# A change to a kernel

A Trainium2 kernel in Tile. Each change is traced through the code before it is run; then its result is given, and at the end why.

## The inputs

From the reference program:

~~~python
D_MODEL = 2048
BATCH = 1
SEQ = 256
DEPTH = 1
DEC_BATCH = 8
DEC_SEQ = 4
PAST_LEN = 1024
PAGE_SIZE = 128
MIX_DIM = D_MODEL
CONV_DIM = MIX_DIM // 2
ATTN_DIM = MIX_DIM - CONV_DIM
HEAD_DIM = 128
N_HEADS = ATTN_DIM // HEAD_DIM
CONV_W = 3
D_FF = 256 * ((8 * D_MODEL // 3 + 255) // 256)
PLE_DIM = 256
Q_BLOCK = 128
N_IN = 3 * CONV_DIM + 3 * ATTN_DIM + N_HEADS
EPS = 1e-6
SCALE = HEAD_DIM ** -0.5
kernel_name = "hymba_fox_shortconv_macaron_step"
_drawn_inputs = setup_inputs
def setup_inputs(seed: int = 0) -> dict:
    key = jax.random.key(seed)
    ks = jax.random.split(key, 32)
    n_pages = PAST_LEN // PAGE_SIZE
    n_used = DEC_BATCH * n_pages
    n_pool = n_used + max(1, n_used // 4)
    nrm = jax.random.normal
    f32 = jnp.float32
    page_table = jax.random.permutation(ks[0], n_pool)[:n_used].reshape(DEC_BATCH, n_pages).astype(jnp.int32)
    def gain(k, n):
        return 1.0 + 0.05 * nrm(k, (DEPTH, n), f32)
    return {
        "x_prompt": nrm(ks[1], (BATCH, SEQ, D_MODEL), f32),
        "x_sample": nrm(ks[2], (DEC_BATCH, DEC_SEQ, D_MODEL), f32),
        "p_prompt": nrm(ks[3], (DEPTH, BATCH, SEQ, PLE_DIM), f32),
        "p_sample": nrm(ks[4], (DEPTH, DEC_BATCH, DEC_SEQ, PLE_DIM), f32),
        "cache_k": nrm(ks[5], (DEPTH, n_pool, PAGE_SIZE, N_HEADS, HEAD_DIM), f32),
        "cache_v": nrm(ks[6], (DEPTH, n_pool, PAGE_SIZE, N_HEADS, HEAD_DIM), f32),
        "cache_logf": jax.nn.log_sigmoid(2.0 + nrm(ks[7], (DEPTH, n_pool, PAGE_SIZE, N_HEADS), f32)),
        "state_conv": nrm(ks[8], (DEPTH, DEC_BATCH, CONV_W - 1, CONV_DIM), f32),
        "page_table": page_table,
        "norm_ffn1": gain(ks[9], D_MODEL),
        "w_ffn1_gate": nrm(ks[10], (DEPTH, D_MODEL, D_FF), f32) * D_MODEL ** -0.5,
        "w_ffn1_up": nrm(ks[11], (DEPTH, D_MODEL, D_FF), f32) * D_MODEL ** -0.5,
        "w_ffn1_down": nrm(ks[12], (DEPTH, D_FF, D_MODEL), f32) * D_FF ** -0.5,
        "norm_mix": gain(ks[13], D_MODEL),
        "w_in": nrm(ks[14], (DEPTH, D_MODEL, N_IN), f32) * D_MODEL ** -0.5,
        "b_f": 2.0 + 0.5 * nrm(ks[15], (DEPTH, N_HEADS), f32),
        "conv_w": nrm(ks[16], (DEPTH, CONV_W, CONV_DIM), f32) * CONV_W ** -0.5,
        "norm_conv_out": gain(ks[17], CONV_DIM),
        "norm_attn_out": gain(ks[18], ATTN_DIM),
        "w_out": nrm(ks[19], (DEPTH, MIX_DIM, D_MODEL), f32) * MIX_DIM ** -0.5,
        "norm_ffn2": gain(ks[20], D_MODEL),
        "w_ffn2_gate": nrm(ks[21], (DEPTH, D_MODEL, D_FF), f32) * D_MODEL ** -0.5,
        "w_ffn2_up": nrm(ks[22], (DEPTH, D_MODEL, D_FF), f32) * D_MODEL ** -0.5,
        "w_ffn2_down": nrm(ks[23], (DEPTH, D_FF, D_MODEL), f32) * D_FF ** -0.5,
        "norm_ple": gain(ks[24], D_MODEL),
        "w_ple_gate": nrm(ks[25], (DEPTH, D_MODEL, D_MODEL), f32) * D_MODEL ** -0.5,
        "w_ple_proj": nrm(ks[26], (DEPTH, PLE_DIM, D_MODEL), f32) * PLE_DIM ** -0.5,
        "norm_final": 1.0 + 0.05 * nrm(ks[27], (D_MODEL,), f32),
    }
def setup_inputs(seed=0):
    import zlib
    import numpy as np
    out = dict(_drawn_inputs(seed))
    spreads = {}
    factors = {'norm_ffn2': 4.126, 'norm_ple': 8.0}
    for name, (base, spread) in spreads.items():
        noise = np.random.default_rng([zlib.crc32(name.encode()), seed]).standard_normal(out[name].shape)
        drawn = base * np.exp(spread * noise) if base else spread * noise
        out[name] = __import__('jax').numpy.asarray(drawn.astype(out[name].dtype))
    for name, factor in factors.items():
        out[name] = (out[name] * factor).astype(out[name].dtype)
    return out
~~~

## The kernel

This version passes the check below. Parts that the changes do not touch are left out, as marked.

~~~python
from contextlib import ExitStack
import numpy as np
import concourse.bass as bass
import concourse.tile as tile
from concourse import mybir
F32 = mybir.dt.float32
F32R = mybir.dt.float32r
I32 = mybir.dt.int32
AF = mybir.ActivationFunctionType
ALU = mybir.AluOpType
AX = mybir.AxisListType
PSUM = bass.MemoryType.PSUM
DRAM = bass.MemoryType.DRAM
P = 128
D = 2048
KT = D // P
SEQ = 256
DB = 8
DT = 4
NS = DB * DT
NT = SEQ + NS
DFF = 5632
NH = 8
CB = 8
PAGES = 8
# ... lines 26 to 32 left out
CONST_COLS = {}
def constants():
    rows = np.arange(P)
    b, h, t = rows // 32, rows % 32 // 4, rows % 4
    parts = []
    def put(name, a):
# ... lines 39 to 41 left out
        at = sum(x.shape[1] for x in parts)
        CONST_COLS[name] = (a.shape[0], at, at + a.shape[1])
        parts.append(full)
    put("ident", np.eye(P))
    put("mean", np.full((P, P), 1.0 / D))
    put("meancol", np.full((P, 1), 1.0 / D))
    put("iota", rows[:, None])
    put("headmask", h[:, None] == np.arange(NH)[None])
    put("tri", np.where(np.arange(P)[None] <= rows[:, None], 0.0, NEG))
# ... lines 51 to 61 left out
def build(nc, tc, ctx, A, O):
    def pool(name, bufs=1, to=ctx, **k):
        return to.enter_context(tc.tile_pool(name=name, bufs=bufs, reuse_waits="tile", **k))
    v, s, g, pe, sy = nc.vector, nc.scalar, nc.gpsimd, nc.tensor, nc.sync
    cst = pool("cst")
    xp = pool("xp")
    rawp = pool("rawp", RAW)
    wsp = pool("wsp", HALVES)
    drp = pool("drp", space=DRAM)
    ps = pool("ps", 1, space=PSUM)
    def bank(tag, bufs):
# ... lines 73 to 100 stand in the diff
    bf = cst.tile([NH, 1], F32, name="bf")
    wf = cst.tile([P, KT, NH], F32, name="wf")
    pidx = cst.tile([64, 1], I32, name="pidx")
    ptb = cst.tile([P, 64], I32, name="ptb")
    idx = cst.tile([P, 64], I32, name="idx")
    def small_loads():
        g.dma_start(bf, A["b_f"].rearrange("(h o) -> h o", o=1))
        g.dma_start(wf, A["w_in"][:, 6144:6152].rearrange("(k p) c -> p k c", p=P))
        g.dma_start(pidx, A["page_table"].rearrange("b (g o) -> (b g) o", o=1))
        g.dma_start(ptb, A["page_table"].rearrange("b g -> (b g)").partition_broadcast(P))
        v.tensor_scalar(idx, ptb, float(P), const("iota"), ALU.mult, ALU.add)
    rs = cst.tile([P, NT], F32, name="rs")
    acc = cst.tile([P, NT], F32, name="acc")
    acc2 = cst.tile([P, NT], F32, name="acc2")
    nt0 = cst.tile([P, NT], F32, name="nt0")
    nt1 = cst.tile([P, NT], F32, name="nt1")
    def rsqrt(out, var, t0, t1, times=1.0):
        v.tensor_scalar(t0, var, times, EPS, ALU.mult, ALU.add)
        s.activation(t1, t0, AF.Sqrt)
# ... lines 120 to 124 left out
    def norm_scale(out, squares, width):
        m = ktbank()
        pe.matmul(m[:, :NT], const("mean"), squares, start=True, stop=True)
        rsqrt(out, m[:, :NT], nt0, nt1, float(D // width))
    def split(hi, lo, x, gcol):
        s.activation(hi, x, AF.Copy, scale=gcol)
        v.scalar_tensor_tensor(lo, x, gcol, hi.bitcast(F32), ALU.mult, ALU.subtract)
    X = {}
# ... lines 133 to 141 stand in the diff
        else:
            sq = work.tile([P, NT], F32, name="sq", tag="sq", bufs=2)
            s.activation(sq, h[:, k, :], AF.Square)
# ... lines 145 to 151 stand in the diff
            if it["kind"] == "w":
                t = rawp.tile([P, it["nk"], 256], F32, name="wraw", tag="raw")
                sy.dma_start(t, it["src"].rearrange("(k p) c -> p k c", p=P))
            else:
                t = rawp.tile([P, NH * P], F32, name="page", tag="raw")
                g.indirect_dma_start(out=t, out_offset=None, in_=it["src"],
                                     in_offset=bass.IndirectOffsetOnAxis(ap=idx[:, it["j"]:it["j"] + 1], axis=0))
            it["tile"] = t
            state["loaded"] += 1
    halves = []
    def split_upto(n):
        while state["split"] < min(n, len(halves)):
            it, j = halves[state["split"]]
# ... lines 165 to 167 left out
            hi = wsp.tile([P, 2, 256], F32R, name="whi", tag="whi")
            lo = wsp.tile([P, 2, 256], F32R, name="wlo", tag="wlo")
            s.activation(hi, x, AF.Copy)
            v.tensor_tensor(lo, x, hi.bitcast(F32), ALU.subtract)
            it["parts"][j] = (hi, lo)
            state["split"] += 1
    def weight(src, k0, nk, c0):
        return dict(kind="w", src=src[k0 * P:(k0 + nk) * P, c0:c0 + 256], nk=nk, parts={})
    def page(src, j):
        return dict(kind="p", src=src, j=j)
    def pair(src, c0, kts, act, evac, k_of=lambda k: k):
        st = {}
        out = []
        chunks = [kts[i:i + 4] for i in range(0, len(kts), 4)]
        for ci, ks in enumerate(chunks):
            it = weight(src, ks[0], len(ks), c0)
            def fn(ci=ci, ks=ks, it=it):
                if ci == 0:
# ... lines 186 to 192 stand in the diff
                        w = slice(b * P, b * P + P)
                        xh, xl = act(k_of(k))
                        f = ci == 0 and j == 0
                        l = last and j == len(ks) - 1
                        pe.matmul(o, hi[:, j % 2, w], xh, start=f, stop=False)
                        pe.matmul(o, hi[:, j % 2, w], xl, start=False, stop=False)
                        pe.matmul(o, lo[:, j % 2, w], xh, start=False, stop=l)
                    if last:
                        evac(b, o)
                state["halves_used"] += len(ks) // 2
            out.append(([it], fn))
        return out
    def run_steps():
        for its, _ in steps:
            items.extend(its)
            for it in its:
                if it["kind"] == "w":
                    halves.extend((it, j) for j in range(0, it["nk"], 2))
        for its, fn in steps:
            load_upto(state["used"] + RAW)
            fn()
# ... lines 214 to 219 stand in the diff
        npairs = DFF // 256
        groups = [range(0, 2)] + [range(p, p + 4) for p in range(2, npairs, 4)]
        H = {}
        for gi, grp in enumerate(groups):
            def start():
                H["hi"] = work().tile([P, 8, NT], F32R, name="hh", tag="hh", bufs=2)
                H["lo"] = work().tile([P, 8, NT], F32R, name="hl", tag="hl", bufs=2)
            do(start)
            for pi, pr in enumerate(grp):
                sg = {}
                def gate(b, o, sg=sg):
                    w = work()
                    t = w.tile([P, NT], F32, name="tg", tag="tg", bufs=2)
                    v.tensor_tensor(t, o, rs, ALU.mult)
                    u = w.tile([P, NT], F32, name="sg", tag="sg", bufs=2)
                    s.activation(u, t, AF.Silu)
                    r = w.tile([P, NT], F32, name="sr", tag="sr", bufs=3)
                    g.tensor_tensor(r, u, rs, ALU.mult)
                    sg[b] = r
                def up(b, o, sg=sg, pi=pi):
                    t = work().tile([P, NT], F32, name="hd", tag="hd", bufs=2)
                    v.tensor_tensor(t, o, sg[b], ALU.mult)
                    k = 2 * pi + b
                    s.activation(H["hi"][:, k, :], t, AF.Copy)
                    v.tensor_tensor(H["lo"][:, k, :], t, H["hi"][:, k, :].bitcast(F32), ALU.subtract)
                steps.extend(pair(wg, pr * 256, list(range(KT)), xact, gate))
                steps.extend(pair(wu, pr * 256, list(range(KT)), xact, up))
# ... lines 247 to 249 left out
            for ob in range(KT // 2):
                def down(b, o, ob=ob, lastg=lastg):
                    k = 2 * ob + b
                    v.scalar_tensor_tensor(h[:, k, :], o, 0.5, h[:, k, :], ALU.mult, ALU.add)
                    if lastg:
                        if k == 0:
                            new_x()
# ... lines 257 to 278 stand in the diff
            t = ktbank()
            pe.transpose(t[:, 0:P], xa[:, 0, w], ident)
# ... lines 281 to 300 stand in the diff
        s.activation(wfh, wf, AF.Copy)
        v.tensor_tensor(wfl, wf, wfh.bitcast(F32), ALU.subtract)
        wh = fp.tile([P, KT, P], F32R, name="wh")
# ... lines 304 to 309 stand in the diff
            pe.matmul(fps[:, :NT], wh[:, k, :], xh, start=k == 0, stop=False)
            pe.matmul(fps[:, :NT], wh[:, k, :], xl, start=False, stop=False)
            pe.matmul(fps[:, :NT], wl[:, k, :], xh, start=False, stop=k == KT - 1)
        def t8(name):
            return fp.tile([NH, NT], F32, name=name)
        z, a, e, u, L, m = (t8(n) for n in ("fz", "fa", "fe", "fu", "fL", "fm"))
        v.tensor_tensor(z, fps[:NH, :NT], rs[:NH, :], ALU.mult)
        v.tensor_scalar(z, z, bf, None, ALU.add)
        v.scalar_tensor_tensor(a, z, -1.0, z, ALU.mult, ALU.max)
        s.activation(e, a, AF.Exp, scale=-1.0)
# ... lines 320 to 329 left out
        FT = fp.tile([NH, SEQ], F32, name="FT")
        ones = fp.tile([64, SEQ], F32, name="ones64")
        v.memset(ones, 1.0)
        v.tensor_tensor_scan(FT, ones[:NH, :], lf[:, :SEQ], 0.0, ALU.mult, ALU.add)
        sy.dma_start(FP, FT)
        np_ = ktbank()
        nat = cst.tile([P, 40], F32, name="nat")
# ... lines 337 to 375 left out
        for gi in range(2):
# ... lines 377 to 384 left out
    def qk_evac(dst, base, scale, name):
        def fn(i):
            def evac(b, o):
                hh = 2 * i + b
                t = ttile(base + hh, F32, name)
                if scale is None:
                    v.tensor_tensor(t, o, rs, ALU.mult)
                else:
                    v.scalar_tensor_tensor(t, o, scale, rs, ALU.mult, ALU.mult)
                dst[hh] = t
            return evac
        return fn
    def natural(dst_prompt, dst_sample, src):
        t = ktbank()
        pe.transpose(t[:, 0:P], src[:, 0:P], ident)
        pe.transpose(t[:, P:2 * P], src[:, P:2 * P], ident)
        pe.transpose(t[:NS, 2 * P:3 * P], src[:, SEQ:], ident)
        v.tensor_copy(dst_prompt, t[:, :2 * P].rearrange("p (j c) -> p j c", c=P))
        v.tensor_copy(dst_sample, t[:NS, 2 * P:3 * P])
    def k_out(i):
        kp = W["kp"][0]
        kn = kp.tile([P, 2, 256], F32, name="kn", tag="kn", bufs=2)
        ks = kp.tile([NS, 256], F32, name="kns", tag="kns", bufs=2)
        for b in range(2):
            natural(kn[:, :, b * P:b * P + P], ks[:, b * P:b * P + P], k_[2 * i + b])
        c = slice(i * 256, i * 256 + 256)
        g.dma_start(O["k_prompt"][:, c].rearrange("(j p) c -> p j c", p=P), kn)
        g.dma_start(O["k_sample"][:, c], ks)
    def v_evac(i):
        def evac(b, o):
# ... lines 415 to 426 stand in the diff
        for b in range(4):
            t = W["tq"][0].tile([P, NH, 32], F32, name=f"qp{gi}{b}", tag=f"t{24 + 4 * gi + b}")
            g.memset(t, 0.0)
            M["qp"][gi, b] = t
        for hh in range(NH):
            for b in range(4):
                v.tensor_copy(M["qp"][gi, b][:, hh, 4 * hh:4 * hh + 4],
                              q[hh][:, SEQ + 16 * gi + 4 * b:SEQ + 16 * gi + 4 * b + 4])
    def fb_load(gi):
        t = W["mix"][0].tile([P, 9 * P], F32, name=f"Fb{gi}", tag="fb", bufs=1)
        g.dma_start(t[:, :PAGES * P], bass.AP(tensor=FS.tensor, offset=FS.offset + gi * 4 * NH * PAGES * P,
                                              ap=[[PAGES * P, 32], [0, 4], [1, PAGES * P]]))
        M["Fb"] = t
        M["s", gi] = W["mix"][0].tile([P, PAGES * P + NS], F32, name=f"s{gi}", tag="s", bufs=2)
    def k_round(gi, r):
# ... lines 442 to 448 stand in the diff
                kT = W["kp"][0].tile([P, 512], F32, name="kT", tag="kT", bufs=3)
                if hh % 2:
# ... lines 451 to 459 stand in the diff
    def new_scores(gi):
        sc = bank("sc", 1)
        for hh in range(NH):
            for b in range(4):
                pe.matmul(sc[32 * b:32 * b + 32, :NS], M["qp"][gi, b][:, hh, :], k_[hh][:, SEQ:],
                          start=hh == 0, stop=hh == NH - 1, tile_position=(0, 32 * b))
        v.scalar_tensor_tensor(M["s", gi][:, PAGES * P:], sc[:, :NS], M["Fq"][gi], M["newbias"][gi], ALU.add, ALU.add)
    def softmax(gi):
        mx = W["mix"][0]
        x = M["s", gi]
        nm = mx.tile([P, 1], F32, name=f"nm{gi}")
        sm = mx.tile([P, 1], F32, name=f"sm{gi}")
        v.tensor_reduce(nm, x, AX.X, ALU.max, negate=True)
        s.activation(x, x, AF.Exp, bias=nm, accum_out=sm)
        ri = mx.tile([P, 1], F32, name=f"ri{gi}")
        v.reciprocal(ri, sm)
        M["hm", gi] = mx.tile([P, NH], F32, name=f"hm{gi}")
        v.tensor_scalar(M["hm", gi], const("headmask"), ri, None, ALU.mult)
    def probs_t(gi):
        pt = W["mix"][0].tile([P, 9 * P], F32, name=f"PT{gi}", tag="fb", bufs=1)
        x = M["s", gi]
        for j in range(2):
            t = ktbank()
            for i in range(4):
                c = (4 * j + i) * P
                pe.transpose(t[:, i * P:i * P + P], x[:, c:c + P], ident)
            v.tensor_copy(pt[:, j * 512:j * 512 + 512], t)
        t = ktbank()
        pe.transpose(t[:NS, :P], x[:, PAGES * P:], ident)
        v.tensor_copy(pt[:NS, 8 * P:], t[:NS, :P])
        M["PT", gi] = pt
    def v_round(gi, r):
        its = [page(A["cache_v"], (4 * gi + b) * PAGES + r) for b in range(4)]
        def fn():
            if r == 0:
                probs_t(gi)
                M["va", gi] = [bank("va", 2), bank("va", 2)]
            for e in range(2):
                for b in range(4):
                    pe.matmul(M["va", gi][e][32 * b:32 * b + 32, :], M["PT", gi][:, r * P + 32 * b:r * P + 32 * b + 32],
                              its[b]["tile"][:, e * 512:e * 512 + 512], start=r == 0, stop=False, tile_position=(0, 32 * b))
            if r == PAGES - 1:
                sample_out(gi)
        return (its, fn)
    def sample_out(gi):
        mx = W["mix"][0]
        for e in range(2):
            for b in range(4):
                pe.matmul(M["va", gi][e][32 * b:32 * b + 32, :], M["PT", gi][:NS, 8 * P + 32 * b:8 * P + 32 * b + 32],
                          M["vs"][:, e * 512:e * 512 + 512], start=False, stop=True, tile_position=(0, 32 * b))
        o = mx.tile([P, P], F32, name="so", tag="so", bufs=2)
        for hh in range(NH):
            src = M["va", gi][hh // 4][:, hh % 4 * P:hh % 4 * P + P]
            m = M["hm", gi][:, hh:hh + 1]
            if hh == 0:
# ... lines 515 to 520 stand in the diff
                      t[:, :P].rearrange("p (b h t) -> p h b t", h=NH, t=DT))
        if gi == 1:
            for hh in range(NH):
                split(za[hh][0][:, SEQ:], za[hh][1][:, SEQ:], M["oS"][:, hh, :], gain("norm_attn_out", hh))
            sq = mx.tile([P, NH, NS], F32, name="sqS")
            s.activation(sq, M["oS"], AF.Square)
            v.tensor_reduce(acc[:, SEQ:], sq.rearrange("p h n -> p n h"), AX.X, ALU.add)
    def prompt_head(hh):
        w = W["vp"][0]
        bk = w.tile([P, SEQ], F32, name="bk", tag="bk", bufs=2)
        g.dma_start(bk, FP[hh, :].partition_broadcast(P))
        m = w.tile([P, 2, P], F32, name="pm", tag="pm", bufs=2)
        g.tensor_tensor(m[:, 0, :], const("tri"), bk[:, 0:P], ALU.subtract)
        g.tensor_tensor(m[:, 1, :], const("tri"), bk[:, P:], ALU.subtract)
        sp = ktbank()
# ... lines 536 to 541 stand in the diff
        v.scalar_tensor_tensor(x[:, 2 * P:], sp[:, 2 * P:3 * P], f1, m[:, 1, :], ALU.add, ALU.add)
        st = w.tile([P, 6], F32, name="pst", tag="pst", bufs=2)
        for j, c in enumerate((slice(0, P), slice(P, 3 * P))):
            v.tensor_reduce(st[:, j:j + 1], x[:, c], AX.X, ALU.max, negate=True)
            s.activation(x[:, c], x[:, c], AF.Exp, bias=st[:, j:j + 1], accum_out=st[:, 2 + j:3 + j])
# ... lines 547 to 557 stand in the diff
        pe.matmul(o[:, P:SEQ], M["vn"][:, 1, c], pT[:, SEQ:], start=False, stop=True)
        za[hh] = (ttile(hh, F32R, f"zah{hh}"), ttile(8 + hh, F32R, f"zal{hh}"))
        split(za[hh][0][:, :SEQ], za[hh][1][:, :SEQ], o[:, :SEQ], gain("norm_attn_out", hh))
        if hh == 0:
            s.activation(acc[:, :SEQ], o[:, :SEQ], AF.Square)
        else:
            sq = w.tile([P, NT], F32, name="sq", tag="sq", bufs=2)
            s.activation(sq[:, :SEQ], o[:, :SEQ], AF.Square)
            g.tensor_tensor(acc[:, :SEQ], acc[:, :SEQ], sq[:, :SEQ], ALU.add)
    def state_in():
        t = W["fp"][0].tile([16, CB * P], F32, name="stn")
        g.dma_start(t, A["state_conv"])
        b = ktbank()
        for i in range(CB):
            pe.transpose(b[:, 16 * i:16 * i + 16], t[:, i * P:i * P + P], ident[:16, :16])
        M["st"] = cst.tile([P, CB, DB, 2], F32, name="st")
        v.tensor_copy(M["st"].rearrange("p i b t -> p (i b t)"), b[:, :CB * 16])
    def conv_pair(i):
        u = {}
        def cevac(b, o):
            t = W["vp"][0].tile([P, NT], F32, name="tC", tag="tC", bufs=3)
            v.tensor_tensor(t, o, rs, ALU.mult)
            g.tensor_tensor(t, t, rs, ALU.mult)
            u["c", b] = t
        def hevac(b, o):
            w = W["vp"][0]
            i8 = 2 * i + b
            ue = w.tile([P, UE], F32, name="ue", tag="ue", bufs=3)
            us = ue[:, 2 + SEQ:].rearrange("p (b t) -> p b t", t=6)
            g.memset(ue[:, 0:2], 0.0)
            g.tensor_copy(us[:, :, 0:2], M["st"][:, i8])
            v.tensor_tensor(ue[:, 2:2 + SEQ], o[:, :SEQ], u["c", b][:, :SEQ], ALU.mult)
            v.tensor_tensor(us[:, :, 2:6], o[:, SEQ:].rearrange("p (b t) -> p b t", t=DT),
                            u["c", b][:, SEQ:].rearrange("p (b t) -> p b t", t=DT), ALU.mult)
            y = w.tile([P, UE - 2], F32, name="cy", tag="cy", bufs=3)
            s.activation(y, ue[:, 0:UE - 2], AF.Copy, scale=gain("conv_w", i8))
            v.scalar_tensor_tensor(y, ue[:, 1:UE - 1], gain("conv_w", 8 + i8), y, ALU.mult, ALU.add)
            v.scalar_tensor_tensor(y, ue[:, 2:UE], gain("conv_w", 16 + i8), y, ALU.mult, ALU.add)
            u["y", b] = y
# ... lines 597 to 602 stand in the diff
                u["n"] = w.tile([18, 256], F32, name="cn", tag="cn", bufs=1)
            v.tensor_copy(u["n"][:, b * P:b * P + P], t[:18, :P])
            if b == 1:
                c = slice(i * 256, i * 256 + 256)
                g.dma_start(O["conv_prompt"][:, c], u["n"][0:2, :])
                g.dma_start(O["conv_sample"][:, c], u["n"][2:18, :])
        def bevac(b, o):
            w = W["vp"][0]
            i8 = 2 * i + b
            t = w.tile([P, NT], F32, name="tB", tag="tB", bufs=3)
            v.tensor_tensor(t, o, rs, ALU.mult)
# ... lines 614 to 619 left out
            split(zc[i8][0], zc[i8][1], t, gain("norm_conv_out", i8))
            if i8 == 0:
                s.activation(acc2, t, AF.Square)
            else:
                sq = w.tile([P, NT], F32, name="sq", tag="sq", bufs=2)
                s.activation(sq, t, AF.Square)
                g.tensor_tensor(acc2, acc2, sq, ALU.add)
        ks = list(range(KT))
        return (pair(A["w_in"], 1024 + i * 256, ks, xact, cevac) + pair(A["w_in"], 2048 + i * 256, ks, xact, hevac)
                + pair(A["w_in"], i * 256, ks, xact, bevac))
# ... lines 630 to 637 stand in the diff
        mx = W["mix"][0]
        M["vn"] = mx.tile([P, 2, NH * P], F32, name="vn")
        M["vs"] = mx.tile([NS, NH * P], F32, name="vs")
        M["oS"] = mx.tile([P, NH, NS], F32, name="oS")
        opened("kp")
        qpad(0)
        qpad(1)
        fb_load(0)
    def between(fill, marks):
        for i, f in enumerate(fill + [None]):
            for m in marks.get(i, []):
                steps.append(m if isinstance(m, tuple) else ([], m))
            if f is not None:
                steps.append(f)
    ks = list(range(KT))
    win = A["w_in"]
    do(mix_start)
    qe = qk_evac(q, 0, SCALE, "q")
# ... lines 656 to 666 stand in the diff
    for i in range(4):
# ... lines 668 to 674 stand in the diff
        marks.setdefault(32 + 3 * r + 1, []).append(v_round(r // PAGES, r % PAGES))
    for hh in range(NH):
# ... lines 677 to 682 stand in the diff
            k = 2 * ob + b
            t = W["vp"][0].tile([P, NT], F32, name="tB", tag="tB", bufs=3)
            v.tensor_tensor(t, o, rs, ALU.mult)
            g.tensor_tensor(h[:, k, :], h[:, k, :], t, ALU.add)
        return evac
    def out_attn(ob):
        def evac(b, o):
            k = 2 * ob + b
            w = W["vp"][0]
            t = w.tile([P, NT], F32, name="tB", tag="tB", bufs=3)
            v.tensor_tensor(t, o, rsa, ALU.mult)
            v.tensor_tensor(h[:, k, :], h[:, k, :], t, ALU.add)
            if k == 0:
                new_x()
            make_x(k, "norm_ffn2", w)
        return evac
    for ob in range(KT // 2):
        steps.extend(pair(A["w_out"], ob * 256, list(range(8)), lambda k: zc[k], out_conv(ob)))
        if ob == 0:
            do(lambda: norm_scale(rsa, acc, CB * P))
# ... lines 703 to 709 stand in the diff
    do(mix_end)
    ffn(A["w_ffn2_gate"], A["w_ffn2_up"], A["w_ffn2_down"], "norm_ple", lambda: W["f2"][0])
    E = {}
    def ple_start():
        closed("f2")
        opened("pl")
        w = W["pl"][0]
        pa = w.tile([P, 2, PLE], F32, name="pa")
        pb = w.tile([NS, PLE], F32, name="pb")
        g.dma_start(pa, A["p_prompt"].rearrange("(j p) c -> p j c", p=P))
        g.dma_start(pb, A["p_sample"])
        E["hi"] = w.tile([P, 2, NT], F32R, name="ph")
        E["lo"] = w.tile([P, 2, NT], F32R, name="plo")
        for k in range(2):
            t = ktbank()
            c = slice(k * P, k * P + P)
            pe.transpose(t[:, 0:P], pa[:, 0, c], ident)
            pe.transpose(t[:, P:2 * P], pa[:, 1, c], ident)
# ... lines 728 to 733 stand in the diff
        sg = {}
        def gate(b, o):
            w = W["pl"][0]
            t = w.tile([P, NT], F32, name="tg", tag="tg", bufs=2)
            v.tensor_tensor(t, o, rs, ALU.mult)
            u = w.tile([P, NT], F32, name="sg", tag="sg", bufs=3)
            s.activation(u, t, AF.Sigmoid)
            sg[b] = u
        def proj(b, o):
            k = 2 * i + b
# ... lines 744 to 754 stand in the diff
    for i in range(KT // 2):
# ... lines 756 to 761 stand in the diff
        pe.matmul(m[:NS, 2:3], acc[:, SEQ:], const("meancol"), start=True, stop=True)
        r, r0, r1 = (w.tile([P, 3], F32, name=n) for n in ("rf", "rf0", "rf1"))
        rsqrt(r[:, 0:2], m[:, 0:2], r0[:, 0:2], r1[:, 0:2])
        rsqrt(r[:NS, 2:3], m[:NS, 2:3], r0[:NS, 2:3], r1[:NS, 2:3])
        yp = O["y_prompt"].rearrange("(j p) c -> p j c", p=P)
        for c in (slice(0, D // 2), slice(D // 2, D)):
            v.tensor_scalar(E["yn"][:, 0, c], E["yn"][:, 0, c], r[:, 0:1], None, ALU.mult)
            s.activation(E["yn"][:, 1, c], E["yn"][:, 1, c], AF.Copy, scale=r[:, 1:2])
            sy.dma_start(yp[:, :, c], E["yn"][:, :, c])
        g.tensor_scalar(E["ys"], E["ys"], r[:NS, 2:3], None, ALU.mult)
        sy.dma_start(O["y_sample"], E["ys"])
        closed("pl")
    do(finish)
    run_steps()
_INS = {
    "x_prompt": (SEQ, D), "x_sample": (NS, D), "p_prompt": (SEQ, PLE), "p_sample": (NS, PLE),
    "cache_k": (-1, NH * P), "cache_v": (-1, NH * P), "cache_logf": (-1, P * NH), "state_conv": (DB * 2, CB * P),
    "page_table": (DB, PAGES), "norm_ffn1": (D,), "w_ffn1_gate": (D, DFF), "w_ffn1_up": (D, DFF),
    "w_ffn1_down": (DFF, D), "norm_mix": (D,), "w_in": (D, 6152), "b_f": (NH,), "conv_w": (3 * CB * P,),
    "norm_conv_out": (CB * P,), "norm_attn_out": (NH * P,), "w_out": (D, D), "norm_ffn2": (D,),
    "w_ffn2_gate": (D, DFF), "w_ffn2_up": (D, DFF), "w_ffn2_down": (DFF, D), "norm_ple": (D,),
    "w_ple_gate": (D, D), "w_ple_proj": (PLE, D), "norm_final": (D,),
}
_OUTS = [
    ("y_prompt", (SEQ, D), (1, SEQ, D)), ("y_sample", (NS, D), (DB, DT, D)),
    ("k_prompt", (SEQ, NH * P), (1, 1, SEQ, NH, P)), ("v_prompt", (SEQ, NH * P), (1, 1, SEQ, NH, P)),
    ("logf_prompt", (SEQ, NH), (1, 1, SEQ, NH)), ("conv_prompt", (2, CB * P), (1, 1, 2, CB * P)),
    ("k_sample", (NS, NH * P), (1, DB, DT, NH, P)), ("v_sample", (NS, NH * P), (1, DB, DT, NH, P)),
    ("logf_sample", (NS, NH), (1, DB, DT, NH)), ("conv_sample", (DB * 2, CB * P), (1, DB, 2, CB * P)),
]
def kernel(**inputs):
# ... lines 793 to 797 left out
    arrays, A, O = {}, {}, {}
    host = {n: np.ascontiguousarray(np.asarray(inputs[n]).reshape(shape)) for n, shape in _INS.items()}
    host["consts"] = constants()
    for name, a in host.items():
        arrays[f"in_{name}_dram"] = a
        A[name] = nc.dram_tensor(f"in_{name}_dram", a.shape, _mybir.dt.from_np(a.dtype), kind="ExternalInput").ap()
    for i, (name, shape, _) in enumerate(_OUTS):
        O[name] = nc.dram_tensor(f"out_{i}_dram", shape, F32, kind="ExternalOutput").ap()
# ... lines 806 to 809 left out
~~~

## The check

Each version is built for the chip and then run in the instruction-level simulator with its race detector on. The run must end, and the outputs must be finite and agree with the reference within bounds. A version can fail by a data race, a semaphore race, a deadlock, NaN or inf, wrong values, a read of memory that it has not written, or a refusal by the build. The simulator fills memory that was never written with NaN and refuses most reads of bytes that still belong to an earlier tile. Tile gives a tile its slot at its first write; tiles of one tag take their slots in the order in which the code first writes them, while other ready work may be reordered; a deadlock over slots is found when the kernel is built. The race detector takes semaphore waits and drains, with what follows from them, as order. Queue order serves between TensorE's matmuls and transposes, except in the row-tile case below; on another engine it does not order a compute instruction's write after an earlier compute instruction's read, whatever the distance. It also counts as data races, when nothing orders them, two engines on one PSUM bank and 32-partition quadrant, reads included; two matmuls from different row tiles of one tiling mode into one bank and quadrant; and two Pool instructions in which different Q7 cores both read or both write the same 16 partitions, the cores being counted from each operand's start partition. A wait on an engine's compute instruction covers its earlier compute instructions. Most reads of SBUF or PSUM bytes last written under another tensor's name are refused, padding included.

## Change 1, to the kernel above

~~~diff
--- before.py
+++ after.py
@@ -73,28 +73,36 @@
         return ps.tile([P, 512], F32, name=tag, tag=tag, bufs=bufs)
     def mmbank():
         return bank("mm", 3)
+    spare = {"tags": [("kt", 2), ("va", 2)], "at": 0}
     def ktbank():
-        return bank("kt", 2)
+        names = [n for n, c in spare["tags"] for _ in range(c)]
+        spare["at"] += 1
+        n = names[spare["at"] % len(names)]
+        return bank(n, dict(spare["tags"])[n])
     cols = A["consts"].shape[1]
     C = cst.tile([P, cols], F32, name="consts")
     h = cst.tile([P, KT, NT], F32, name="h")
-    s.dma_start(C, A["consts"])
     def const(name):
         r, a, b = CONST_COLS[name]
         return C[:r, a:b]
     ident = const("ident")
-    gn = cst.tile([120, P], F32, name="gn")
     gT = cst.tile([P, 120], F32, name="gT")
-    at = 0
     G = {}
-    for name in ("norm_ffn1", "norm_mix", "norm_ffn2", "norm_ple", "norm_final", "norm_conv_out", "norm_attn_out", "conv_w"):
-        n = A[name].shape[0] // P
-        s.dma_start(gn[at:at + n, :], A[name].rearrange("(k p) -> k p", p=P))
-        G[name] = at
-        at += n
-    gps = ktbank()
-    pe.transpose(gps[:, :120], gn, ident[:120, :120])
-    v.tensor_copy(gT, gps[:, :120])
+    def load_gains(names, at):
+        rows = sum(A[n].shape[0] for n in names) // P
+        t = cst.tile([rows, P], F32, name=f"gn{at}")
+        r = 0
+        for name in names:
+            n = A[name].shape[0] // P
+            s.dma_start(t[r:r + n, :], A[name].rearrange("(k p) -> k p", p=P))
+            G[name] = at + r
+            r += n
+        return t, at
+    def turn_gains(t, at):
+        b = ktbank()
+        r = t.shape[0]
+        pe.transpose(b[:, :r], t, ident[:r, :r])
+        v.tensor_copy(gT[:, at:at + r], b[:, :r])
     def gain(name, k):
         a = G[name] + k
         return gT[:, a:a + 1]
@@ -133,9 +141,9 @@
     def new_x():
         X["hi"] = xp.tile([P, KT, NT], F32R, name="xh", tag="xh")
         X["lo"] = xp.tile([P, KT, NT], F32R, name="xl", tag="xl")
-    def make_x(k, gname, work, sq_eng=None):
+    def make_x(k, gname, work):
         split(X["hi"][:, k, :], X["lo"][:, k, :], h[:, k, :], gain(gname, k))
-        squares(k, work, sq_eng)
+        squares(k, work)
     def squares(k, work, sq_eng=None):
         if k == 0:
             s.activation(acc, h[:, k, :], AF.Square)
@@ -145,7 +153,7 @@
             (sq_eng or g).tensor_tensor(acc, acc, sq, ALU.add)
     steps = []
     items = []
-    state = dict(loaded=0, split=0, used=0, halves_used=0)
+    state = dict(loaded=0, split=0, used=0, halves_used=0, chunk=0)
     def load_upto(n):
         while state["loaded"] < min(n, len(items)):
             it = items[state["loaded"]]
@@ -186,7 +194,10 @@
                     st["ps"] = [mmbank(), mmbank()]
                 last = ci == len(chunks) - 1
                 split_upto(state["halves_used"] + HALVES)
+                state["chunk"] += 1
                 for b in range(2):
+                    if b == 1:
+                        run_deferred()
                     o = st["ps"][b][:, :NT]
                     for j, k in enumerate(ks):
                         hi, lo = it["parts"][j // 2 * 2]
@@ -214,6 +225,15 @@
             state["used"] += len(its)
     def do(fn):
         steps.append(([], fn))
+    deferred = []
+    def defer(fn, chunks=1):
+        deferred.append((state["chunk"] + chunks, fn))
+    def run_deferred(force=False):
+        due = [d for d in deferred if force or d[0] <= state["chunk"]]
+        for d in due:
+            deferred.remove(d)
+        for _, fn in due:
+            fn()
     def xact(k):
         return X["hi"][:, k, :], X["lo"][:, k, :]
     def ffn(wg, wu, wd, nextgain, work):
@@ -257,22 +277,22 @@
                         make_x(k, nextgain, work())
                 steps.extend(pair(wd, ob * 256, list(range(k0, k0 + nb)),
                                   lambda k: (H["hi"][:, k, :], H["lo"][:, k, :]), down, k_of=lambda k, k0=k0: k - k0))
-        do(lambda: norm_scale(rs, acc, D))
+        do(lambda: defer(lambda: norm_scale(rs, acc, D)))
     W = {}
-    def opened(name):
+    def opened(name, side="left"):
         st = ExitStack()
-        W[name] = (pool(name, to=st), st)
+        W[name] = (pool(name, to=st, side=side), st)
     def closed(name):
         W.pop(name)[1].close()
-    st0 = ExitStack()
-    xs = pool("xs", to=st0)
-    new_x()
-    for c in range(4):
+    def x_load(c):
+        xs = W["xs"][0]
         cs = slice(c * 512, c * 512 + 512)
-        xa = xs.tile([P, 2, 512], F32, name="xa", tag="xa", bufs=3)
-        xb = xs.tile([NS, 512], F32, name="xb", tag="xb", bufs=3)
-        s.dma_start(xa, A["x_prompt"][:, cs].rearrange("(j p) c -> p j c", p=P))
+        xa = xs.tile([P, 2, 512], F32, name="xa", tag="xa", bufs=4)
+        xb = xs.tile([NS, 512], F32, name="xb", tag="xb", bufs=4)
+        sy.dma_start(xa, A["x_prompt"][:, cs].rearrange("(j p) c -> p j c", p=P))
         s.dma_start(xb, A["x_sample"][:, cs])
+        return xa, xb
+    def x_turn(c, xa, xb):
         for i in range(4):
             k = 4 * c + i
             w = slice(i * P, i * P + P)
@@ -281,20 +301,51 @@
             pe.transpose(t[:, P:2 * P], xa[:, 1, w], ident)
             pe.transpose(t[:, 2 * P:NT], xb[:, w], ident[:NS, :NS])
             v.tensor_copy(h[:, k, :], t[:, :NT])
-            make_x(k, "norm_ffn1", xs)
-    norm_scale(rs, acc, D)
-    st0.close()
+            split(X["hi"][:, k, :], X["lo"][:, k, :], h[:, k, :], gain("norm_ffn1", k))
+    def x_squares(c):
+        for k in range(4 * c, 4 * c + 4):
+            squares(k, W["xs"][0])
+    new_x()
+    opened("xs", "right")
     do(lambda: opened("f1"))
     ffn(A["w_ffn1_gate"], A["w_ffn1_up"], A["w_ffn1_down"], "norm_mix", lambda: W["f1"][0])
-    steps.insert(40, ([], small_loads))
     do(lambda: closed("f1"))
+    def first(i, c):
+        run = steps[i][1]
+        def fn():
+            x_turn(c, *xin[c])
+            run()
+            x_squares(c)
+            if c == 3:
+                norm_scale(rs, acc, D)
+                closed("xs")
+        steps[i] = (steps[i][0], fn)
+    for c in range(4):
+        first(2 + c, c)
+    def later_loads():
+        t = load_gains(["norm_mix", "norm_ffn2", "norm_ple", "norm_final", "norm_conv_out", "norm_attn_out", "conv_w"], 16)
+        turn_gains(*t)
+        small_loads()
+    steps.insert(60, ([], later_loads))
+    a, b = CONST_COLS["ident"][1:]
+    s.dma_start(C[:, a:b], A["consts"][:, a:b])
+    g1 = load_gains(["norm_ffn1"], 0)
+    for its, _ in steps[2:6]:
+        items.extend(its)
+    xin = []
+    for c in range(4):
+        xin.append(x_load(c))
+        load_upto(c + 1)
+    items.clear()
+    s.dma_start(C[:, b:], A["consts"][:, b:])
+    turn_gains(*g1)
     M = {}
     q, k_, za, zc = [None] * NH, [None] * NH, [None] * NH, [None] * CB
     def ttile(i, dt, name):
         return W["tq"][0].tile([P, NT], dt, name=name, tag=f"t{i}")
     FS = drp.tile([DB, NH, PAGES, P], F32, name="FS")
     FP = drp.tile([NH, SEQ], F32, name="FP")
-    def fgate():
+    def fsplit():
         fp = W["fp"][0]
         wfh = fp.tile([P, KT, NH], F32R, name="wfh")
         wfl = fp.tile([P, KT, NH], F32R, name="wfl")
@@ -304,6 +355,10 @@
         wl = fp.tile([P, KT, P], F32R, name="wl")
         v.tensor_copy(wh.rearrange("p k (r c) -> p k r c", c=NH), wfh.bitcast(F32).unsqueeze(2).to_broadcast([P, KT, 16, NH]))
         v.tensor_copy(wl.rearrange("p k (r c) -> p k r c", c=NH), wfl.bitcast(F32).unsqueeze(2).to_broadcast([P, KT, 16, NH]))
+        M["wf"] = wh, wl
+    def fgate():
+        fp = W["fp"][0]
+        wh, wl = M["wf"]
         fps = mmbank()
         for k in range(KT):
             xh, xl = xact(k)
@@ -415,12 +470,14 @@
             hh = 2 * i + b
             t = W["kp"][0].tile([P, NT], F32, name="vt", tag="vt", bufs=2)
             v.tensor_tensor(t, o, rs, ALU.mult)
-            c = slice(hh * P, hh * P + P)
-            natural(M["vn"][:, :, c], M["vs"][:, c], t)
-            if b == 1:
-                c = slice(i * 256, i * 256 + 256)
-                g.dma_start(O["v_prompt"][:, c].rearrange("(j p) c -> p j c", p=P), M["vn"][:, :, c])
-                g.dma_start(O["v_sample"][:, c], M["vs"][:, c])
+            def out():
+                c = slice(hh * P, hh * P + P)
+                natural(M["vn"][:, :, c], M["vs"][:, c], t)
+                if b == 1:
+                    c = slice(i * 256, i * 256 + 256)
+                    g.dma_start(O["v_prompt"][:, c].rearrange("(j p) c -> p j c", p=P), M["vn"][:, :, c])
+                    g.dma_start(O["v_sample"][:, c], M["vs"][:, c])
+            defer(out)
         return evac
     def qpad(gi):
         M.setdefault("qp", {})
@@ -442,7 +499,8 @@
         its = [page(A["cache_k"], (4 * gi + b) * PAGES + r) for b in range(4)]
         def fn():
             sc = bank("sc", 1)
-            for hh in range(NH):
+            kTs = {}
+            def turn(hh):
                 t = ktbank()
                 for b in range(4):
                     pe.transpose(t[:, b * P:b * P + P], its[b]["tile"][:, hh * P:hh * P + P], ident)
@@ -451,9 +509,17 @@
                     v.tensor_copy(kT, t)
                 else:
                     s.activation(kT, t, AF.Copy)
+                kTs[hh] = kT
+            def score(hh):
                 for b in range(4):
-                    pe.matmul(sc[32 * b:32 * b + 32, :P], M["qp"][gi, b][:, hh, :], kT[:, b * P:b * P + P],
+                    pe.matmul(sc[32 * b:32 * b + 32, :P], M["qp"][gi, b][:, hh, :], kTs[hh][:, b * P:b * P + P],
                               start=hh == 0, stop=hh == NH - 1, tile_position=(0, 32 * b))
+            for hh in range(NH):
+                turn(hh)
+                if hh >= 2:
+                    score(hh - 2)
+            score(NH - 2)
+            score(NH - 1)
             c = slice(r * P, r * P + P)
             v.scalar_tensor_tensor(M["s", gi][:, c], sc[:, :P], M["Fq"][gi], M["Fb"][:, c], ALU.add, ALU.subtract)
         return (its, fn)
@@ -515,6 +581,9 @@
                 v.tensor_scalar(o, src, m, None, ALU.mult)
             else:
                 v.scalar_tensor_tensor(o, src, m, o, ALU.mult, ALU.add)
+        defer(lambda: sample_turn(gi, o))
+    def sample_turn(gi, o):
+        mx = W["mix"][0]
         t = ktbank()
         pe.transpose(t[:, :P], o, ident)
         v.tensor_copy(M["oS"][:, :, 16 * gi:16 * gi + 16].rearrange("p h (b t) -> p h b t", t=DT),
@@ -536,6 +605,10 @@
         pe.matmul(sp[:, 0:P], q[hh][:, 0:P], k_[hh][:, 0:P], start=True, stop=True)
         pe.matmul(sp[:, P:3 * P], q[hh][:, P:SEQ], k_[hh][:, 0:SEQ], start=True, stop=True)
         x = w.tile([P, 3 * P], F32, name="px", tag="px", bufs=2)
+        defer(lambda: prompt_soft(hh, bk, m, sp, x), 0)
+        defer(lambda: prompt_turn(hh, x), 2)
+    def prompt_soft(hh, bk, m, sp, x):
+        w = W["vp"][0]
         f0, f1 = M["nat"][:, 16 + hh:17 + hh], M["nat"][:, 24 + hh:25 + hh]
         v.scalar_tensor_tensor(x[:, 0:P], sp[:, 0:P], f0, m[:, 0, :], ALU.add, ALU.add)
         v.scalar_tensor_tensor(x[:, P:2 * P], sp[:, P:2 * P], f1, bk[:, 0:P], ALU.add, ALU.subtract)
@@ -547,11 +620,16 @@
         v.reciprocal(st[:, 4:6], st[:, 2:4])
         for j, c in enumerate((slice(0, P), slice(P, 3 * P))):
             v.tensor_scalar(x[:, c], x[:, c], st[:, 4 + j:5 + j], None, ALU.mult)
+    def prompt_turn(hh, x):
+        w = W["vp"][0]
         t = ktbank()
         for j in range(3):
             pe.transpose(t[:, j * P:j * P + P], x[:, j * P:j * P + P], ident)
         pT = w.tile([P, 3 * P], F32, name="pT", tag="pT", bufs=2)
         s.activation(pT, t[:, :3 * P], AF.Copy)
+        defer(lambda: prompt_values(hh, pT))
+    def prompt_values(hh, pT):
+        w = W["vp"][0]
         o = ktbank()
         c = slice(hh * P, hh * P + P)
         pe.matmul(o[:, :SEQ], M["vn"][:, 0, c], pT[:, :SEQ], start=True, stop=False)
@@ -597,6 +675,9 @@
             uc = w.tile([P, 18], F32, name="uc", tag="uc", bufs=2)
             v.tensor_copy(uc[:, 0:2], ue[:, SEQ:SEQ + 2])
             v.tensor_copy(uc[:, 2:18].rearrange("p (b t) -> p b t", t=2), us[:, :, 4:6])
+            defer(lambda: conv_out(b, uc))
+        def conv_out(b, uc):
+            w = W["vp"][0]
             t = ktbank()
             pe.transpose(t[:18, :P], uc, ident)
             if b == 0:
@@ -630,8 +711,7 @@
     def mix_start():
         opened("tq")
         opened("fp")
-        fgate()
-        state_in()
+        fsplit()
     def kv_start():
         closed("fp")
         opened("mix")
@@ -656,11 +736,15 @@
     ke = qk_evac(k_, 8, None, "k")
     for i in range(4):
         steps.extend(pair(win, 3072 + i * 256, ks, xact, qe(i)))
+        if i == 0:
+            do(fgate)
+            do(state_in)
+    do(lambda: run_deferred(True))
     do(kv_start)
     fill, marks = [], {}
     for i in range(4):
         fill += pair(win, 4096 + i * 256, ks, xact, ke(i))
-        marks[4 * i + 4] = [lambda i=i: k_out(i)]
+        marks[4 * i + 4] = [lambda i=i: defer(lambda: k_out(i))]
     for r in range(PAGES):
         marks.setdefault(2 * r + 1, []).append(k_round(0, r))
     marks[16] += [lambda: new_scores(0), lambda: softmax(0), lambda: fb_load(1), lambda: new_scores(1)]
@@ -668,7 +752,8 @@
         fill += pair(win, 5120 + i * 256, ks, xact, v_evac(i))
     for r in range(PAGES):
         marks.setdefault(16 + 2 * r + 1, []).append(k_round(1, r))
-    marks.setdefault(32, []).extend([lambda: softmax(1), lambda: closed("kp"), lambda: opened("vp")])
+    marks.setdefault(32, []).extend([lambda: run_deferred(True), lambda: softmax(1), lambda: closed("kp"), lambda: opened("vp"),
+                                      lambda: spare.update(tags=[("kt", 2), ("sc", 1)])])
     for i in range(CB // 2):
         fill += conv_pair(i)
     for r in range(2 * PAGES):
@@ -677,6 +762,8 @@
         marks.setdefault(32 + 5 * hh + 2, []).append(lambda hh=hh: prompt_head(hh))
     between(fill, marks)
     rsa = cst.tile([P, NT], F32, name="rsa")
+    do(lambda: run_deferred(True))
+    do(lambda: spare.update(tags=[("kt", 2), ("va", 2)]))
     do(lambda: norm_scale(rs, acc2, CB * P))
     def out_conv(ob):
         def evac(b, o):
@@ -703,7 +790,7 @@
     for ob in range(KT // 2):
         steps.extend(pair(A["w_out"], ob * 256, list(range(8, 16)), lambda k: za[k - 8], out_attn(ob)))
     def mix_end():
-        norm_scale(rs, acc, D)
+        defer(lambda: norm_scale(rs, acc, D))
         for n in ("vp", "mix", "tq"):
             closed(n)
         opened("f2")
@@ -728,6 +815,8 @@
             pe.transpose(t[:, 2 * P:NT], pb[:, c], ident[:NS, :NS])
             s.activation(E["hi"][:, k, :], t[:, :NT], AF.Copy)
             v.tensor_tensor(E["lo"][:, k, :], t[:, :NT], E["hi"][:, k, :].bitcast(F32), ALU.subtract)
+        E["one"] = w.tile([P, 1], F32, name="one")
+        v.memset(E["one"], 1.0)
         E["yn"] = w.tile([P, 2, D], F32, name="yn")
         E["ys"] = w.tile([NS, D], F32, name="ys")
     def ple_pair(i):
@@ -744,11 +833,13 @@
             w = W["pl"][0]
             v.tensor_tensor(sg[b], o, sg[b], ALU.mult)
             v.tensor_tensor(h[:, k, :], h[:, k, :], sg[b], ALU.add)
+            y = w.tile([P, NT], F32, name="yt", tag="yt", bufs=3)
+            s.activation(y, h[:, k, :], AF.Copy, scale=gain("norm_final", k))
             squares(k, w, v)
-            y = w.tile([P, NT], F32, name="yt", tag="yt", bufs=2)
-            s.activation(y, h[:, k, :], AF.Copy, scale=gain("norm_final", k))
             c = slice(k * P, k * P + P)
-            natural(E["yn"][:, :, c], E["ys"][:, c], y)
+            if k == KT - 1:
+                s.activation(E["one"], E["one"], AF.Sqrt)
+            defer(lambda: natural(E["yn"][:, :, c], E["ys"][:, c], y))
         return (pair(A["w_ple_gate"], i * 256, ks, xact, gate)
                 + pair(A["w_ple_proj"], i * 256, [0, 1], lambda k: (E["hi"][:, k, :], E["lo"][:, k, :]), proj))
     do(ple_start)
@@ -756,6 +847,7 @@
         steps.extend(ple_pair(i))
     def finish():
         w = W["pl"][0]
+        run_deferred(True)
         m = ktbank()
         for j in range(2):
             pe.matmul(m[:, j:j + 1], acc[:, j * P:j * P + P], const("meancol"), start=True, stop=True)
~~~

### Trace

1. Hunks in order.
- `ktbank` rotates over the tags in `spare`: first kt (2) and va (2), later kt and sc (1).
- The gain load becomes `load_gains` plus `turn_gains`, in two parts of `gT`.
- `make_x` loses `sq_eng`; `state` gains `chunk`.
- `pair` calls `run_deferred()` at `b == 1`; `defer` is new.
- The ffn tail defers `norm_scale(rs, acc, D)`.
- Input loading becomes `x_load`, `x_turn` and `x_squares`; `first(2 + c, c)` wraps four steps; pool xs moves to the right side.
- `later_loads` goes in at step 60, and the consts load is in two pieces.
- `fgate` is split into `fsplit` and `fgate`, the latter after q pair 0.
- `v_evac`, `k_out`, `conv_out`, `sample_turn`, prompt soft/turn/values and the y transposes are deferred.
- `k_round` pipelines its transposes by two heads.
- `mix_end` defers its norm; the ple part gains `E["one"]`, and yt goes from 2 to 3 buffers.

2. PSUM tags. mm 3, kt 2, sc 1 and va 2 make 8 tiles of [P, 512] F32, each 2 KiB, so 8 banks. The Trainium skill's PSUM page gives 8 banks of 2 KiB per partition. Does a spare user collide with the real va pair? `v_round(0, 0)` takes va at mark 33, and mark 32 has already run `spare.update(tags=[("kt", 2), ("sc", 1)])`. The last `bank("sc", 1)` is in `k_round(1, 7)`, mark 31. After `between`, va returns to the rotation, following the last `v_round` at mark 78. The ownership is clean.

3. Gains. `gT` has 120 columns. norm_ffn1 has 2048/128 = 16 rows at 0. The later set has 16*4 + 8 + 8 + 24 = 104 rows at 16, ending at 120. Who reads the later columns first? `make_x(k, "norm_mix", ...)` runs inside the `lastg` downs of ffn1. ffn1 has 22 pairs in 6 groups and each pair's gate and up take 8 steps, so step 60 comes far earlier. `G` is filled when `later_loads` runs, and `gain` looks up at call time. Closed.

4. The ident piece. `ident` is the first `put`, so a = 0 and b = 128. `s.dma_start(C[:, b:], ...)` writes the remaining columns, "mean" included, before any step runs. `turn_gains(*g1)` reads ident[:16, :16], already written. Closed.

5. The step indices that `first` wraps. `do(lambda: opened("f1"))` is step 0. In `ffn`, the first group's `do(start)` is step 1. Then `pair(wg, 0, list(range(KT)), xact, gate)` appends one step per chunk of 4 from 16 k values, which gives four steps, 2 to 5. The up pair takes 6 to 9. The insert at 60 moves none of these.

6. Early loads. `items.extend(its)` over `steps[2:6]` gives four items, and `load_upto(c + 1)` loads items 0 to 3. `items.clear()` follows, and `run_steps` extends from the steps again, so the first four items are the same dicts and `state["loaded"]` = 4 agrees. The xa tag has 4 buffers for four tiles held at once. Closed.

7. The first wrapped trip, step 2, c = 0. `x_turn(0, *xin[0])` writes h and X for k = 0 to 3. `run()` is chunk ci = 0 with ks = [0, 1, 2, 3], so its matmuls read only those k. `last` is False and no evac runs. Then `x_squares(0)` writes acc from `s.activation(acc, h[:, k, :], AF.Square)` at k = 0. A middle trip, c = 2, has k = 8 to 11 written and then read, again with no evac.

8. The last wrapped trip, step 5, c = 3. `x_turn(3, ...)` writes k = 12 to 15. Then `run()` is chunk ci = 3, and `last = ci == len(chunks) - 1` is 3 == 3, True. Its inner loop ends with `if last:` / `evac(b, o)`, and evac is `gate`. `gate` issues `v.tensor_tensor(t, o, rs, ALU.mult)`, then Silu, then `g.tensor_tensor(r, u, rs, ALU.mult)`, for b = 0 and again for b = 1. Only after `run()` returns come `x_squares(c)` and `if c == 3: norm_scale(rs, acc, D)`.

9. Does anything write `rs` before that? It is created by `rs = cst.tile([P, NT], F32, name="rs")`, with no memset beside it. Its writers are the `norm_scale(rs, ...)` calls. The old one before the steps (`norm_scale(rs, acc, D)` with `st0.close()`) is removed. The new calls are the one after `run()` at c == 3, the deferred ones after ffn1 and ffn2, the one on acc2, and the one in `mix_end`; all come later than the gate in step 5. Could `run_deferred` at `b == 1` write it? Nothing is in `deferred` yet: the first `defer` is in the step after ffn1. Also, b = 0's evac precedes b = 1's `run_deferred`. Left-out lines 120 to 124 sit inside or after `rsqrt`, and lines 26 to 32, 39 to 41 and 51 to 61 precede `rs`, so no printed write of `rs` is earlier.

10. Can reordering save it? Dependencies follow the order of the code: the read of `rs` is traced first, so the later write counts as a write after a read and must stay behind it. Even at its earliest, `norm_scale` reads an acc complete only after `x_squares(3)`. So the first gate multiplies by bytes never written. In the simulator these are NaN, and as the tile has its slot only at its first write, the read precedes the slot as well.

11. The other deferred norms. After ffn1 the deferred `norm_scale` runs at `b == 1` of q pair 0's first chunk; its evac comes in the fourth, and `fgate` follows. ple and ffn2 likewise begin with a four-chunk gate. Those orders hold; only the start reverses the order.

12. Deferred tiles. v_evac holds two vt tiles (bufs=2) until the next chunk, or until the forced run at mark 32 before `closed("kp")`. yt holds two of 3. Prompt soft, turn and values run at about chunk +1, +2 and +3 while heads are five fills apart, so px and pT at 2 suffice. `sample_turn(1)`, deferred from mark 78, runs at fill 78 and writes acc[:, SEQ:] before `norm_scale(rsa, acc, ...)`. No earlier fault appears there.

13. k_round's `kTs` holds up to three kT tiles (turn(hh) before score(hh-2)), and the tag has bufs=3. The last reader of the oldest is `score(hh - 2)`, issued ahead of turn(hh + 1). Closed.

14. Ranking. The read of `rs` in step 5 is met in the first gate pair, is certain on every schedule and precedes the deferred norms, the deferred tiles and `k_round`. The forecast is a read of memory never written; were it let through, the NaN would spread through H into h.

Verdict before the run: it reads memory that it has not written, or goes out of bounds (chance of passing: 3 in 100).

### Result

The version read memory that it had not written, or went out of bounds.

~~~text
RuntimeError: Attempt to read data for sbuf tensor rs_80 (id: 14) accessed memory that's uninitialized
~~~

## Trying a fix

Trace steps 8 to 10 found this fault: tensor rs_80 (id: 14) in the message is the `rs` tile. Its uninitialized read is `v.tensor_tensor(t, o, rs, ALU.mult)` in `gate`, evacuated from `run()` at c == 3. The squares and norm must precede that call.

~~~diff
--- before.py
+++ after.py
@@ -315,8 +315,11 @@
         def fn():
             x_turn(c, *xin[c])
+            if c == 3:
+                x_squares(c)
+                norm_scale(rs, acc, D)
             run()
-            x_squares(c)
-            if c == 3:
-                norm_scale(rs, acc, D)
+            if c < 3:
+                x_squares(c)
+            else:
                 closed("xs")
         steps[i] = (steps[i][0], fn)
~~~

Three trips have accumulated k = 0 to 11 in `acc`; the fourth now adds 12 to 15 and writes `rs` before either evacuation. The norm bank comes from the kt and va rotation beside the open mm pair, so no bank is added, and `closed("xs")` stays last. The stopped run never exercised the later deferred evacuations, where a hidden race or wrong value remains possible, though the printed orders look sound. Chance of passing: 77 in 100.

The patched version passed the check.

The run confirms that `x_squares(c)` and `norm_scale(rs, acc, D)` before `run()` at c == 3 give both evacuations a written `rs`; the patched version was not run on a chip. The patch cures the fault. In code order the fourth chunk's matmuls now follow its squares and the norm's matmul, which the change had put behind them. A place in `pair` between the last matmul and `evac(b, o)` at b == 0 would leave the matmuls of b == 0 ahead of both; no run tested that.

## Why change 1 failed

The deciding rule is one of order in the code: a tile read earlier in program order than its first write has no producer to wait for. Before the change, `norm_scale(rs, acc, D)` stood ahead of `st0.close()` and of every step, which protected the gates. A chip would be harmed too (not run): the gate would multiply by whatever bytes lay in that SBUF slot, not by the norm.

The trace in hindsight. The forecast was right. Steps 8 and 9 decided it, and they hold: `last` is true at c == 3, and the only printed writers of `rs` come later. Recounted: 16 gain rows at 0, then 16*4 + 8 + 8 + 24 = 104 rows up to 120; 8 PSUM banks; the last `k_round` at mark 31 and the last `v_round` at 78.

Step 9 leans on left-out lines 120 to 124, where `rsqrt` likely writes its `out`; the message confirms that nothing had written the bytes read. The simulator refused the read, so the NaN course of steps 10 and 14 was not seen. Steps 2, 11, 12 and 13 agree with the patched version, which keeps those lines and passed. The trace named no second fault, and the runs showed none.

To carry over. When work is moved into wrapped steps around a chunked matmul, check which chunk runs the evacuation callback and that every tile the callback reads is written, in code order, before the callback reads it.
